# A change to a kernel

A Trainium2 kernel in Tile. Each change is traced through the code before it is run; then its result is given, and at the end why.

## The inputs

From the reference program:

~~~python
D_MODEL = 1024
BATCH = 1
SEQ = 512
DEPTH = 2
A_HEADS = 8
A_HEAD_DIM = 64
IDX_HEADS = 8
IDX_DIM = 64
TOPK_MAX = 256
B_HEADS = 8
Q_RANK = 256
KV_RANK = 128
NOPE_DIM = 64
ROPE_DIM = 32
V_DIM = 64
ROPE_THETA = 10000.0
NUM_BUCKETS = 32
MAX_DISTANCE = 128
D_FF = 2816
CONV_WIDTH = 3
Q_BLOCK = 128
LN_EPS = 1e-5
RMS_EPS = 1e-6
DEEPNORM_ALPHA = (2 * DEPTH) ** 0.25
DEEPNORM_BETA = (8 * DEPTH) ** -0.25
A_WIDTH = A_HEADS * A_HEAD_DIM
B_WIDTH = B_HEADS * V_DIM
SPLIT_SIZES = (A_WIDTH, A_WIDTH, A_WIDTH, IDX_HEADS * IDX_DIM, IDX_DIM, IDX_HEADS,
               Q_RANK, KV_RANK, ROPE_DIM, D_MODEL, D_MODEL)
IN_WIDTH = sum(SPLIT_SIZES)
CHUNK = 64
N_A_LAYERS = DEPTH // 2
N_B_LAYERS = DEPTH - N_A_LAYERS
RET_HEADS = 8
RET_QK_DIM = D_MODEL // RET_HEADS
RET_V_DIM = 2 * RET_QK_DIM
RET_QK_WIDTH = RET_HEADS * RET_QK_DIM
RET_WIDTH = RET_HEADS * RET_V_DIM
RET_IN_WIDTH = 2 * RET_QK_WIDTH + 2 * RET_WIDTH
DIFF_HEADS = 8
DIFF_V_DIM = 2 * DIFF_HEAD_DIM
EPS = 1e-6
def setup_inputs(seed=0):
    out = dict(first_inputs(seed))
    for name, value in second_inputs(seed + 1).items():
        if name != "x":
            out[name + "_2"] = value
    return out
def setup_inputs(seed=0):
    import zlib
    import numpy as np
    out = dict(_drawn_inputs(seed))
    spreads = {}
    factors = {'rel_bias': 8.0,
     'b_ada': 4.835,
     'q_norm_g': 8.0,
     'kv_norm_g': 8.0,
     'conv_b': 8.0,
     'kv_norm_2': 3.154,
     'lam_q2_2': 25.488,
     'lam_k2_2': 200.0,
     'sub_norm_b_2': 119.314,
     'lam_k1_2': 4.104}
    for name, (base, spread) in spreads.items():
        noise = np.random.default_rng([zlib.crc32(name.encode()), seed]).standard_normal(out[name].shape)
        drawn = base * np.exp(spread * noise) if base else spread * noise
        out[name] = jnp.asarray(drawn.astype(out[name].dtype))
    for name, factor in factors.items():
        out[name] = (out[name] * factor).astype(out[name].dtype)
    return out
~~~

## The kernel

This version passes the check below. Parts that the changes do not touch are left out, as marked.

~~~python
import math
from contextlib import ExitStack
import numpy as np
import concourse.bass as bass
import concourse.tile as tile
from concourse import mybir
from concourse._compat import with_exitstack
F32 = mybir.dt.float32
F32R = mybir.dt.float32r
I32 = mybir.dt.int32
BF16 = mybir.dt.bfloat16
AF = mybir.ActivationFunctionType
ALU = mybir.AluOpType
P = 128
S = 512
D = 1024
KD = D // P
NT = S // P
DEPTH = 2
HEADS = 8
D_FF = 2816
NF = D_FF // P
BUCKETS = 32
TOPK = 128
ALPHA = (2 * DEPTH) ** 0.25
LN_EPS = 1e-5
RMS_EPS = 1e-6
RAW, RING = 2, 3
NEG = -1e30
TAKEN = -1e38
LAMBDA_INIT = 0.8 - 0.6 * math.exp(-0.3 * (DEPTH - 1))
_VECS = [("c", KD)]
# ... lines 33 to 40 left out
NV = _o
def _t5_thresholds():
    n = np.arange(0, 512)
    ratio = np.log(np.maximum(n, 1) / 16.0) / math.log(8.0)
    bucket = np.where(n < 16, n, np.minimum(16 + np.floor(ratio * 16 + 1e-9).astype(np.int64), BUCKETS - 1))
    return [int(np.argmax(bucket >= b)) for b in range(BUCKETS)]
# ... lines 47 to 81 left out
def kernel_body(ctx: ExitStack, tc: tile.TileContext, A: dict, out: bass.AP, upto=99, probe=None):
    nc = tc.nc
    const = ctx.enter_context(tc.tile_pool(name="const", bufs=1))
    wp = ctx.enter_context(tc.tile_pool(name="wp", bufs=RING))
    big = ctx.enter_context(tc.tile_pool(name="big", bufs=8))
    mid = ctx.enter_context(tc.tile_pool(name="mid", bufs=1))
    tiny = ctx.enter_context(tc.tile_pool(name="tiny", bufs=24))
    psum = ctx.enter_context(tc.tile_pool(name="psum", bufs=2, space=bass.MemoryType.PSUM))
    dram = ctx.enter_context(tc.tile_pool(name="dram", bufs=1, space=bass.MemoryType.DRAM))
    count = [0]
    def nm(s):
        count[0] += 1
        return f"{s}_{count[0]}"
    slots = {"t": 20, "l": 5, "pT": 10, "d": 8, "ada": 4, "acc": 2}
    def m_t(shape=(P, S), dt=F32, tag="t"):
        return mid.tile(list(shape), dt, tag=tag, name=nm(tag), bufs=slots[tag])
    def d_t(shape=(P, S), dt=F32):
        return m_t(shape, dt, "d")
    def from_dram(src, n=S, tag="d"):
        t = m_t(tag=tag)
        nc.sync.dma_start(t[:, :n], src)
        return t[:, :n] if n < S else t
    def spill(t):
        d = dram.tile([P, S], F32, name=nm("keep"))
        nc.gpsimd.dma_start(d, t)
        return d
    def b_t(shape=(P, 4, S), dt=F32R):
        return big.tile(list(shape), dt, tag="b", name=nm("b"))
    banks = {"pj": 3, "lg": 2, "tr": 2, "po": 1}
    def ps_t(shape=(P, S), tag="pj"):
        return psum.tile(list(shape), F32, tag=tag, name=nm(tag), bufs=banks[tag])
    def all_banks():
        t = [ps_t(tag=tag) for tag in ("tr", "tr", "pj", "pj", "pj", "lg", "lg", "po")]
        return [t[2 * i:2 * i + 2] for i in range(NT)]
    class Feed:
        def __init__(self):
            self.q = []
        def add(self, *gens):
            self.q += gens
        def tick(self, n=1):
            while n and self.q:
                try:
                    next(self.q[0])
                    n -= 1
                except StopIteration:
                    self.q.pop(0)
        def until(self, done):
            while not done():
                assert self.q
                self.tick()
        def flush(self):
            while self.q:
                self.tick()
    bg = Feed()
    def s_t(shape):
        return tiny.tile(list(shape), F32, tag="s", name=nm("s"))
    act = nc.scalar.activation
    vts = nc.vector.tensor_scalar
    vtt = nc.vector.tensor_tensor
    stt = nc.vector.scalar_tensor_tensor
    def f(ap):
        return ap.bitcast(F32)
    def split_sb(src, hi, lo):
        act(hi, src, AF.Copy)
        vtt(lo, src, f(hi), op=ALU.subtract)
    def split_new(src, tag="t"):
        n = src.shape[-1]
        hi, lo = m_t(dt=F32R, tag=tag)[:, :n], m_t(dt=F32R, tag=tag)[:, :n]
        split_sb(src, hi, lo)
        return hi, lo
    def mm3(ps, parts, start=True, stop=True):
        n = 3 * len(parts)
        i = 0
        for a, b in ((0, 2), (0, 3), (1, 2)):
            for p in parts:
                nc.tensor.matmul(ps, lhsT=p[a], rhs=p[b], start=start and i == 0, stop=stop and i == n - 1)
                i += 1
    def wload(src, n=1024):
        raw = wp.tile([P, 1024], F32, tag="raw", name=nm("raw"), bufs=RAW)
        nc.sync.dma_start(raw[:, :n], src)
        hi = wp.tile([P, 1024], F32R, tag="hi", name=nm("hi"))
        lo = wp.tile([P, 1024], F32R, tag="lo", name=nm("lo"))
        split_sb(raw[:, :n], hi[:, :n], lo[:, :n])
        return hi, lo
    def proj_T(hT, w, n=P):
        ps = ps_t()
        mm3(ps[:n], [(w[0][:, k * n:(k + 1) * n], w[1][:, k * n:(k + 1) * n], hT[0][k // 4][:, k % 4, :],
                      hT[1][k // 4][:, k % 4, :]) for k in range(KD)])
        return ps
    def proj_g(hT, src, done):
        w, ps = wload(src), ps_t()
        for n, (a, b) in enumerate(((0, 0), (0, 1), (1, 0))):
            for k in range(KD):
                nc.tensor.matmul(ps, lhsT=w[a][:, k * P:(k + 1) * P], rhs=hT[b][k // 4][:, k % 4, :],
                                 start=n == 0 and k == 0, stop=n == 2 and k == KD - 1)
            yield
        done(ps)
    def cload(name, src, shape, dt=F32):
        t = const.tile(list(shape), dt, tag=name, name=name)
        nc.scalar.dma_start(t, src)
        return t
    ident = cload("ident", A["ident"], [P, P])
    vec = cload("vec", A["vec"], [P, NV])
    small = cload("small", A["small"], [P, 4])
    tri = cload("tri", A["tri"], [P, S])
    def V(name):
        o, w = VOFF[name]
        return vec[:, o:o + w]
    ones_f = const.tile([P, 2], F32, tag="ones_f", name="ones_f")
    nc.vector.memset(ones_f, 1.0)
    ones = const.tile([P, 2], F32R, tag="ones", name="ones")
    nc.vector.tensor_copy(ones, ones_f)
    mhalf = const.tile([P, 4], F32, tag="mhalf", name="mhalf")
    nc.vector.memset(mhalf, -0.5)
    def rows(src, n):
        return bass.AP(tensor=src.tensor, offset=src.offset, ap=[[0, P], [1, n]])
    def rsqrt(var, eps, n, mul=1.0):
        v = s_t([P, 4])
        vts(v[:, :n], var, mul, eps, op0=ALU.mult, op1=ALU.add)
        r = s_t([P, 4])
        nc.gpsimd.tensor_tensor(r[:, :n], v[:, :n], mhalf[:, :n], op=ALU.pow)
        return r
    silu_c = const.tile([P, KD], F32, tag="silu_c", name="silu_c")
    act(silu_c, V("c"), AF.Silu)
    mod = {}
    def mod_acc(l, i, early, out):
        acc = [m_t(tag="acc"), m_t(tag="acc")]
        for k in range(KD):
            src = A["w_ada"][l, k * P:(k + 1) * P, i * D:(i + 1) * D]
            if early:
                raw = wp.tile([P, 1024], F32, tag="raw", name=nm("raw"), bufs=RAW)
                nc.sync.dma_start(raw, src)
                part = [raw[:, q * S:(q + 1) * S] for q in range(2)]
            else:
                part = [m_t(tag="ada") for q in range(2)]
                for q in range(2):
                    nc.sync.dma_start(part[q], src[:, q * S:(q + 1) * S])
            for q in range(2):
                if k == 0:
                    vts(acc[q], part[q], silu_c[:, 0:1], None, op0=ALU.mult)
                else:
                    stt(acc[q], part[q], silu_c[:, k:k + 1], acc[q], op0=ALU.mult, op1=ALU.add)
            yield
        out += [split_new(t) for t in acc]
        yield
        yield
    def mod_cols(l, i, early=False):
        acc = []
        yield from mod_acc(l, i, early, acc)
        ps = ps_t([P, KD, 2])
        for k in range(KD):
            c = slice((k % 4) * P, (k % 4 + 1) * P)
            for a in range(2):
                nc.tensor.matmul(ps[:, k, :], lhsT=acc[k // 4][a][:, c], rhs=ones, start=a == 0, stop=a == 1)
        r = const.tile([P, KD], F32, tag=f"mod{i}", name=nm("mod"))
        vtt(r, ps[:, :, 0], V(f"b_ada{l}")[:, i * KD:(i + 1) * KD], op=ALU.add)
        mod[l, i] = r
    def mod_row(l, i, scale):
        acc = []
        yield from mod_acc(l, i, False, acc)
        d = dram.tile([1, D], F32, name=nm("row"))
        for q in range(2):
            brow = m_t(tag="ada")
            o = i * D + q * S
            nc.sync.dma_start(brow[0:1, :], A["b_ada"][l:l + 1, o:o + S])
            ps = ps_t()
            for a in range(2):
                nc.tensor.matmul(ps[0:2], lhsT=ones, rhs=acc[q][a], start=a == 0, stop=a == 1)
            g = m_t()
            vtt(g[0:1], ps[0:1], brow[0:1], op=ALU.add)
            vts(g[0:1], g[0:1], scale, None, op0=ALU.mult)
            nc.gpsimd.dma_start(d[0:1, q * S:(q + 1) * S], g[0:1])
        mod[l, i] = d[0]
    def to_T(z, tt, outs):
        for q in range(2):
            ps = ps_t([P, 4, P], "tr")
            for k in range(4):
                nc.tensor.transpose(ps[:, k, :], z[q][:, k * P:(k + 1) * P], ident)
            cols = slice(tt * P, (tt + 1) * P)
            for a, b, hT in outs:
                hf = m_t([P, 4, P], tag="l")
                for k in range(4):
                    c = q * 4 + k
                    if k % 2:
                        act(hf[:, k, :], ps[:, k, :], AF.Identity, scale=a[:, c:c + 1],
                            bias=0.0 if b is None else b[:, c:c + 1])
                    elif b is None:
                        vts(hf[:, k, :], ps[:, k, :], a[:, c:c + 1], None, op0=ALU.mult)
                    else:
                        vts(hf[:, k, :], ps[:, k, :], a[:, c:c + 1], b[:, c:c + 1], op0=ALU.mult, op1=ALU.add)
                split_sb(hf, hT[0][q][:, :, cols], hT[1][q][:, :, cols])
    def new_hT():
        return [b_t(), b_t()], [b_t(), b_t()]
    def position_tables():
        pI = m_t(dt=I32)
        nc.sync.dma_start(pI, rows(A["positions"], S))
        pf = m_t()
        nc.vector.tensor_copy(pf, pI)
        rI = m_t(dt=I32)
        vtt(rI, pI, pI[:, 0:1].to_broadcast([P, S]), op=ALU.subtract)
        rel = m_t()
        nc.vector.tensor_copy(rel, rI)
        ang = m_t()
        vts(ang, pf, small[:, 1:2], None, op0=ALU.mult)
        tabs = []
        big_ = 12582912.0
        c1, c2 = 6.28125, float(np.float32(0.00193500518798828125))
        c3 = float(np.float32(2 * math.pi - c1 - c2))
        for turn, add in ((0.25, math.pi / 2), (0.0, 0.0)):
            k = m_t()
            vts(k, ang, 1.0 / (2 * math.pi), turn, op0=ALU.mult, op1=ALU.add)
            vts(k, k, big_, None, op0=ALU.add)
            vts(k, k, -big_, None, op0=ALU.add)
            r = m_t()
            stt(r, k, -c1, ang, op0=ALU.mult, op1=ALU.add)
            stt(r, k, -c2, r, op0=ALU.mult, op1=ALU.add)
            stt(r, k, -c3, r, op0=ALU.mult, op1=ALU.add)
            vts(r, r, add, 3.1415925, op0=ALU.add, op1=ALU.min)
            vts(r, r, -3.1415925, None, op0=ALU.max)
            t = const.tile([P, S], F32, tag=f"rope{len(tabs)}", name=f"rope{len(tabs)}")
            act(t, r, AF.Sin)
            tabs.append(t)
        vts(tabs[1], tabs[1], small[:, 2:3], None, op0=ALU.mult)
        return rel, tabs[0], tabs[1]
    bias_d = dram.tile([HEADS, S, S], F32, name="bias_d")
    def rel_bias(rel):
        rb = V("relb")
        dl = s_t([P, 8])
        vtt(dl, rb[:, 0:8], rb[:, 8:16], op=ALU.subtract)
        vts(dl, dl, 8.0, None, op0=ALU.mult)
        dh, dr = [s_t([P, 8]).bitcast(F32R) for _ in range(2)]
        nc.vector.tensor_copy(dh, dl)
        vtt(dr, dl, f(dh), op=ALU.subtract)
        tabs = [m_t([P, 4, P], F32R) for _ in range(2)]
        zero = m_t([P, 4, P], tag="ada")
        nc.vector.memset(zero, 0.0)
        for t, d in zip(tabs, (dh, dr)):
            nc.vector.tensor_copy(t, zero)
            for g in range(4):
                for q in range(4):
                    c = g * 32 + q * 8
                    nc.vector.tensor_copy(t[q * 32:(q + 1) * 32, g, c:c + 8], f(d)[q * 32:(q + 1) * 32, :])
        thr = const.tile([P, P], F32, tag="thr", name="thr")
        for q in range(4):
            r = slice(q * 32, (q + 1) * 32)
            vts(thr[r], rel[r, q::4], small[r, 0:1], None, op0=ALU.subtract)
        for s in range(S // 16):
            n = (s // 8 + 1) * P
            ps = ps_t(tag="lg")
            for g in range(4):
                m = m_t(dt=F32R, tag="pT")
                vts(m[:, :n], rel[:, :n], thr[:, s * 4 + g:s * 4 + g + 1], None, op0=ALU.is_le)
                for i in range(2):
                    nc.tensor.matmul(ps[:, :n], lhsT=tabs[i][:, g, :], rhs=m[:, :n], start=g == 0 and i == 0,
                                     stop=g == 3 and i == 1)
            o = m_t(tag="ada")
            act(o[:, :n], ps[:, :n], AF.Copy)
            dst = bass.AP(tensor=bias_d.tensor, offset=bias_d.offset + s * 16 * S,
                          ap=[[S, 16], [S * S, HEADS], [1, n]])
            nc.gpsimd.dma_start(dst, o[:, :n])
            yield
    def softmax_rows(ps, mask, n, scale, l=None):
        l = m_t(tag="l") if l is None else l
        mx = s_t([P, 1])
        nc.vector.tensor_tensor_reduce(l[:, :n], ps[:, :n], mask, scale=-scale, scalar=3e38, op0=ALU.add,
                                       op1=ALU.min, accum_out=mx)
        sm = s_t([P, 1])
        act(l[:, :n], l[:, :n], AF.Exp, bias=mx, scale=-1.0, accum_out=sm)
        return l, sm
    def recip(x):
        r = s_t([P, 1])
        nc.vector.reciprocal(r, x)
        return r
    def new_pT(g):
        return [[m_t([P, 2, 256], F32R, "pT") for _ in range(2)] for _ in range(g + 1)]
    def p_to_T(p, i, pT):
        ps = ps_t([P, 4, P], "tr")
        for j in range(i + 1):
            nc.tensor.transpose(ps[:, j, :], p[:, j * P:(j + 1) * P], ident)
        c = slice((i % 2) * P, (i % 2 + 1) * P)
        for g in range(i // 2 + 1):
            m = min(2, i + 1 - 2 * g)
            hi, lo = [t[:, :m, c] for t in pT[g]]
            src = ps[:, 2 * g:2 * g + m, :]
            act(hi, src, AF.Copy)
            vtt(lo, src, f(hi), op=ALU.subtract)
    def attend(prep, vst, mask, scale, y, tick):
        units = [(h, i) for h in range(HEADS) for i in range(NT)]
        qk, soft, pT, po, masks = {0: prep(0)}, {}, {}, {}, {}
        for n in range(-2, len(units) + 6):
            if 0 <= n + 2 < len(units):
                masks[n + 2] = mask(*units[n + 2])
            if 0 <= n < len(units):
# ... lines 375 to 383 left out
                p, sm = softmax_rows(ps, m[0], w, scale, m[1])
                act(p[:, :w], p[:, :w], AF.Copy, scale=recip(sm))
                soft[n] = p
            if 0 <= n - 3 < len(units):
# ... lines 388 to 391 left out
            if 0 <= n - 5 < len(units) and units[n - 5][1] % 2:
                h, i = units[n - 5]
                g = i // 2
                if g == 0:
                    po[h] = ps_t(tag="po")
                w = pT.pop((h, g))
                for st in range(2 * g + 2):
                    o = P if st == 2 * g + 1 else 0
                    for a in range(2):
                        nc.tensor.matmul(po[h][:, g * 256 + o:(g + 1) * 256], lhsT=vst[h // 4][:, st, h % 4, :, :],
                                         rhs=w[st // 2][a][:, st % 2, o:], start=st == 0 and a == 0,
                                         stop=st == 2 * g + 1 and a == 1)
                if g == 1:
                    if h % 2 == 0:
                        y[h // 2] = m_t()
                    t = m_t(tag="l")
                    act(t[0:64], po[h][64:128], AF.Copy)
                    vtt(y[h // 2][(h % 2) * 64:(h % 2) * 64 + 64], po[h][0:64], t[0:64], op=ALU.add)
            if n >= 0:
                tick()
    def v_stack(vst, ps, tt):
        for g in range(2):
            src = ps[:, g * 256:(g + 1) * 256].rearrange("p (h d) -> p h d", h=4)
            act(vst[g][:, tt, :, 0, :], src, AF.Copy)
            vtt(vst[g][:, tt, :, 1, :], src, f(vst[g][:, tt, :, 0, :]), op=ALU.subtract)
    def new_vst():
        return [b_t([P, 4, 4, 2, 64]) for _ in range(2)]
    def mixer(l, hT, tabs):
        cosr, sinr = tabs
        if probe:
            probe("@misc", None)
        bg.tick(2)
        w = wload(A["w_in"][l, 0])
        ps = proj_T(hT, w)
        ik = m_t(dt=F32R), m_t(dt=F32R)
        for o in (0, 64):
            act(ik[0][o:o + 64], ps[0:64], AF.Copy)
            vtt(ik[1][o:o + 64], ps[0:64], f(ik[0][o:o + 64]), op=ALU.subtract)
        ms = m_t()
        act(ms[64:128], ps[64:128], AF.Copy)
        psw = ps_t([P, NT, 32], "tr")
        for tt in range(NT):
            nc.tensor.transpose(psw[:, tt, :], ms[64:96, tt * P:(tt + 1) * P], ident[64:96, 64:96])
        iw = const.tile([P, NT, 8], F32, tag="iw", name=nm("iw"))
        vts(iw, psw[:, :, 16:24], HEADS ** -0.5, None, op0=ALU.mult)
        t1, t2 = m_t(), m_t()
        vtt(t1[64:80], ms[64:80], cosr[64:80], op=ALU.mult)
        vtt(t2[64:80], ps[96:112], sinr[64:80], op=ALU.mult)
        vtt(t1[64:80], t1[64:80], t2[64:80], op=ALU.add)
# ... lines 441 to 443 left out
        vtt(t3[96:112], t3[96:112], t4[96:112], op=ALU.subtract)
        nc.sync.dma_start(t1[80:96], t3[96:112])
        krt = m_t(dt=F32R)
        kr = krt[0:32], krt[32:64]
        split_sb(t1[64:96], kr[0], kr[1])
        if probe:
            probe(f"kr{l}", f(kr[0]))
        def norm_T(psl, gname, width, tick):
            raw = []
            for ps in psl:
                r = m_t()
                act(r, ps, AF.Copy)
                raw.append(r)
            n = len(raw)
            rT = []
            ss = s_t([P, 4 * n])
            for i, r in enumerate(raw):
                ps = ps_t([P, NT, P], "tr")
                for tt in range(NT):
                    nc.tensor.transpose(ps[:, tt, :], r[:, tt * P:(tt + 1) * P], ident)
                o = m_t([P, NT, P])
                for tt in range(NT):
                    sq = m_t()
                    act(sq[:, :P], ps[:, tt, :], AF.Square, accum_out=ss[:, i * 4 + tt:i * 4 + tt + 1])
                act(o, ps, AF.Copy)
                rT.append(o)
                tick()
            tot = ss[:, 0:4]
            if n == 2:
# ... lines 473 to 476 left out
            for i, o in enumerate(rT):
                for tt in range(NT):
                    vts(o[:, tt, :], o[:, tt, :], rs[:, tt:tt + 1], None, op0=ALU.mult)
                ps = ps_t([P, NT, P], "tr")
                for tt in range(NT):
                    nc.tensor.transpose(ps[:, tt, :], o[:, tt, :], ident)
                g = V(gname)[:, i:i + 1]
                nf = m_t([P, NT, P])
                act(nf, ps, AF.Copy, scale=g)
                hi, lo = d_t(dt=F32R), d_t(dt=F32R)
                split_sb(nf.rearrange("p a b -> p (a b)"), hi, lo)
                res.append((hi, lo))
                tick()
            return res
        bg.tick(2)
        if probe:
            probe("@idx", None)
        sc = [None] + [m_t() for _ in range(3)]
        for j in range(4):
            bg.tick(3)
            w = wload(A["w_in"][l, 4 + j])
            ps = proj_T(hT, w)
            iq = m_t(dt=F32R), m_t(dt=F32R)
            act(iq[0], ps, AF.Copy)
            vtt(iq[1], ps, f(iq[0]), op=ALU.subtract)
            for h in (2 * j, 2 * j + 1):
                hr = slice((h % 2) * 64, (h % 2) * 64 + 64)
                for i in range(1, NT):
                    n = (i + 1) * P
                    c = slice(i * P, n)
                    ps = ps_t(tag="lg")
                    mm3(ps[:, :n], [(iq[0][hr, c], iq[1][hr, c], ik[0][hr, :n], ik[1][hr, :n])])
                    r = m_t()
                    act(r[:, :n], ps[:, :n], AF.Relu, scale=0.125)
                    if h == 0:
                        vts(sc[i][:, :n], r[:, :n], iw[:, i, 0:1], None, op0=ALU.mult)
                    else:
                        stt(sc[i][:, :n], r[:, :n], iw[:, i, h:h + 1], sc[i][:, :n], op0=ALU.mult, op1=ALU.add)
        sel = [tri[:, S - P:]]
        for i in range(1, NT):
            sel.append(const.tile([P, (i + 1) * P], BF16, tag=f"sel{i}", name=nm("sel")))
        def topk():
# ... lines 519 to 523 left out
            for _ in range(TOPK // 8):
                for i in range(1, NT):
# ... lines 526 to 528 left out
                    nc.vector.match_replace(sc[i][:, :n], m8, sc[i][:, :n], TAKEN)
                    yield
            for i in range(1, NT):
                n = (i + 1) * P
                vts(sel[i], sc[i][:, :n], 0.1 * TAKEN, NEG, op0=ALU.is_gt, op1=ALU.mult)
        feed = Feed()
        def gate(j, a, out):
            def done(ps):
                th = m_t()
                act(th, ps, AF.Tanh, scale=0.5)
                out[j] = spill(th)
            return proj_g(hT, A["w_in"][l, 20 + 2 * j + a], done)
        ta, tb = {}, {}
        feed.add(*[gate(j, 0, ta) for j in range(KD)])
        top = Feed()
        top.add(topk())
        def tick_t():
            top.tick(6)
            feed.tick(3)
        if probe:
            probe("@norm", None)
        w = wload(A["w_in"][l, 1])
        psk = proj_T(hT, w)
        psq = []
        for c in (2, 3):
            bg.tick(2)
            top.tick(3)
            w = wload(A["w_in"][l, c])
            psq.append(proj_T(hT, w))
        ckv = norm_T([psk], f"kvn{l}", 128, tick_t)[0]
        cq = norm_T(psq, f"qn{l}", 256, tick_t)
        if probe:
            probe(f"ckv{l}", f(ckv[0]))
            probe(f"cq{l}", f(cq[0][0]))
        while feed.q or top.q:
            tick_t()
        if probe:
            probe("@mla", None)
        yb = {}
        wv = wload(A["w_uv"][l], S)
        vst = new_vst()
        for tt in range(NT):
            ps = ps_t()
            c = slice(tt * P, (tt + 1) * P)
            mm3(ps, [(ckv[0][:, c], ckv[1][:, c], wv[0][:, :S], wv[1][:, :S])])
            v_stack(vst, ps, tt)
        wr = [wload(A["w_uqr"][l, a], S) for a in range(2)]
        qr = []
        for g in range(2):
            pss = []
            for o in range(2):
                ps = ps_t()
                c = slice((o * 2 + g) * P, (o * 2 + g + 1) * P)
                mm3(ps, [(wr[a][0][:, c], wr[a][1][:, c], cq[a][0], cq[a][1]) for a in range(2)])
                pss.append(ps)
            t, u = m_t(), m_t(tag="l")
            vtt(t, pss[0], cosr, op=ALU.mult)
            vtt(u, pss[1], sinr, op=ALU.mult)
            vtt(t, t, u, op=ALU.add)
            qr.append(t)
        nope = {}
        def prep_b(h):
            j, o = divmod(h, 2)
            if o == 0:
                w = split_new(from_dram(A["w_nope"][l, j], 384))
                for b in range(2):
                    ps = ps_t()
                    if b:
                        mm3(ps, [(w[0][:, (a + 1) * P:(a + 2) * P], w[1][:, (a + 1) * P:(a + 2) * P], cq[a][0], cq[a][1])
                                 for a in range(2)])
                    else:
                        mm3(ps, [(w[0][:, :P], w[1][:, :P], ckv[0], ckv[1])])
                    t = m_t()
                    act(t, ps, AF.Copy)
                    nope[b] = t
            r = slice(o * 64, o * 64 + 64)
            k = m_t(dt=F32R), m_t(dt=F32R)
            split_sb(nope[0][r], k[0][0:64], k[1][0:64])
# ... lines 607 to 632 left out
        def qk_a(j):
            qka[j] = []
            for a in range(2):
                def done(ps):
                    t = m_t(dt=F32R), m_t(dt=F32R)
                    act(t[0], ps, AF.Copy)
                    vtt(t[1], ps, f(t[0]), op=ALU.subtract)
                    qka[j].append(t)
                yield from proj_g(hT, A["w_in"][l, 8 + 2 * j + a], done)
# ... lines 642 to 648 left out
        def branch(a, y, done):
            hi, lo = b_t(), b_t()
            for j in range(4):
                split_sb(y[j], hi[:, j, :], lo[:, j, :])
            for jj in range(4):
                w = wload(A["w_branch"][l, a, jj])
                for j in range(2):
                    ps = ps_t()
                    mm3(ps, [(w[0][:, (j * 4 + k) * P:(j * 4 + k + 1) * P], w[1][:, (j * 4 + k) * P:(j * 4 + k + 1) * P],
                              hi[:, k, :], lo[:, k, :]) for k in range(4)])
                    done(2 * jj + j, ps)
                    yield
        ya = {}
        mb = {}
        def done_b(j, ps):
            th = from_dram(tb[j], tag="t")
            stt(th, th, 1.0, ps, op0=ALU.add, op1=ALU.mult)
            mb[j] = spill(th)
        feed.add(qk_a(1), qk_a(2), qk_a(3), branch(1, yb, done_b))
        bg.add(mod_row(l, 2, 0.5), mod_cols(l, 3), mod_cols(l, 4))
        def prep_a(h):
            j, o = divmod(h, 2)
            feed.until(lambda: len(qka.get(j, [])) == 2)
            hr = slice(o * 64, o * 64 + 64)
            return [(t[0][hr], t[1][hr]) for t in qka[j]]
        def mask_a(h, i):
            n = (i + 1) * P
            b = d_t()[:, :n]
            nc.scalar.dma_start(b, bias_d[h, i * P:n, :n])
            nc.gpsimd.tensor_tensor(b[:, :n], b[:, :n], sel[i], op=ALU.add)
            return b[:, :n], b
        def tick_a():
            feed.tick(1)
            bg.tick(1)
# ... lines 683 to 690 left out
        def done_a(j, ps):
            th, m = from_dram(ta[j]), from_dram(mb[j])
            stt(th, th, 1.0, ps, op0=ALU.add, op1=ALU.mult)
            vtt(th, th, m, op=ALU.add)
            split_sb(th, merged[j // 4 * 2][:, j % 4, :], merged[j // 4 * 2 + 1][:, j % 4, :])
        for _ in branch(0, ya, done_a):
            pass
        return [(merged[j // 4 * 2][:, j % 4, :], merged[j // 4 * 2 + 1][:, j % 4, :]) for j in range(KD)]
    def bcast_row(src):
        return [from_dram(rows(src[q * S:(q + 1) * S], S)) for q in range(2)]
    def residual(xo, y, gB):
        r = []
        for q in range(2):
            x = from_dram(xo[q])
            t = m_t()
            vtt(t, y[q], gB[q], op=ALU.mult)
            stt(t, x, ALPHA, t, op0=ALU.mult, op1=ALU.add)
            r.append(t)
        return r
    def layer_norm(t, eps=LN_EPS):
        st = s_t([P, 2, 6])
        for q in range(2):
            nc.vector.bn_stats(st[:, q, :], t[q])
        mv = s_t([P, 2])
        nc.vector.bn_aggr(mv, st)
        r = rsqrt(mv[:, 1:2], eps, 1)
        nm_ = s_t([P, 1])
        stt(nm_, mv[:, 0:1], -1.0, r[:, 0:1], op0=ALU.mult, op1=ALU.mult)
        for q in range(2):
            act(t[q], t[q], AF.Identity, scale=r[:, 0:1], bias=nm_)
    def gain_shift(z, gB, bB):
        for q in range(2):
            nc.gpsimd.tensor_tensor(z[q], z[q], gB[q], op=ALU.mult)
            nc.gpsimd.tensor_tensor(z[q], z[q], bB[q], op=ALU.add)
    def affine(l, which, sh, sc):
        g, b = V(f"{which}_g{l}"), V(f"{which}_b{l}")
        a = const.tile([P, KD], F32, tag="aff_a", name=nm("aff_a"), bufs=2)
        c = const.tile([P, KD], F32, tag="aff_b", name=nm("aff_b"), bufs=2)
        stt(a, sc, 1.0, g, op0=ALU.add, op1=ALU.mult)
        stt(c, sc, 1.0, b, op0=ALU.add, op1=ALU.mult)
        vtt(c, c, sh, op=ALU.add)
        return a, c
    def out_proj(lhs, src, nk, consume, tail=3):
        pss = all_banks()
        def go_(k, x, w, tt):
            c = slice(tt * P, (tt + 1) * P)
            for n, (a, b) in enumerate(((0, 0), (0, 1), (1, 0))):
                for q in range(2):
                    nc.tensor.matmul(pss[tt][q], lhsT=x[a][:, c], rhs=w[b][:, q * S:(q + 1) * S],
                                     start=k == 0 and n == 0, stop=k == nk - 1 and n == 2)
        for k in range(nk - tail):
            w, x = wload(src(k)), lhs(k)
            for tt in range(NT):
                go_(k, x, w, tt)
        ops = [(k, lhs(k), wload(src(k))) for k in range(nk - tail, nk)]
        for tt in range(NT):
            for k, x, w in ops:
                go_(k, x, w, tt)
            consume(tt, pss[tt])
    def rms_scale(z, x):
        ss = s_t([P, 2])
        for q in range(2):
            act(m_t(), x[q], AF.Square, accum_out=ss[:, q:q + 1])
        tot = s_t([P, 1])
        vtt(tot, ss[:, 0:1], ss[:, 1:2], op=ALU.add)
        r = rsqrt(tot, RMS_EPS, 1, mul=1.0 / D)
        for q in range(2):
            vts(z[q], x[q], r[:, 0:1], None, op0=ALU.mult)
    xr = [[A["x"][tt * P:(tt + 1) * P, q * S:(q + 1) * S] for q in range(2)] for tt in range(NT)]
    if probe:
        probe("@mod0", None)
    rel, cosr, sinr = position_tables()
    bg.add(mod_cols(0, 1, True), mod_cols(0, 0, True))
    bg.flush()
    sc1, sh1 = mod[0, 1], mod[0, 0]
    a0 = const.tile([P, KD], F32, tag="a0", name="a0")
    vts(a0, sc1, 1.0, None, op0=ALU.add)
    hT = new_hT()
    bg.add(rel_bias(rel))
    bg.tick(12)
    for tt in range(NT):
        to_T([from_dram(t) for t in xr[tt]], tt, [(a0, sh1, hT)])
    if probe:
        probe("hT", f(hT[0][0][:, 0, :]))
        probe("cosr", cosr)
        probe("sinr", sinr)
    if upto <= 0:
        return
    for l in range(DEPTH):
        merged = mixer(l, hT, (cosr, sinr))
        if probe:
            probe(f"merged{l}", f(merged[0][0]))
        if upto <= 1:
            return
        if probe:
            probe("@wout", None)
        g1, sh2, sc2 = mod[l, 2], mod[l, 3], mod[l, 4]
        a, b = affine(l, "ln1", sh2, sc2)
        gT, gB, bB = bcast_row(g1), bcast_row(A["ln_rows"][l, 0]), bcast_row(A["ln_rows"][l, 1])
        new = [None] * NT
        hT = new_hT()
        def mixed(tt, ps):
            z = residual(xr[tt], ps, gT)
            layer_norm(z)
            to_T(z, tt, [(a, b, hT)])
            gain_shift(z, gB, bB)
            new[tt] = [spill(t) for t in z]
        out_proj(lambda k: merged[k], lambda k: A["w_out"][l, k * P:(k + 1) * P], KD, mixed)
        xr = new
        if probe:
            probe(f"x1_{l}", xr[0][0])
        aT = [t[:, k, :] for t in [b_t(dt=F32) for _ in range(4)] for k in range(4)] + [m_t() for _ in range(NF - 16)]
        cw, cb = V(f"cw{l}"), V(f"cb{l}")
        bg.add(mod_row(l, 5, 1.0))
        if l + 1 < DEPTH:
            bg.add(mod_cols(l + 1, 0), mod_cols(l + 1, 1))
        if probe:
            probe("@up", None)
        for j in range(NF):
            uu = []
            for a_ in range(2):
                bg.tick()
                ps = proj_T(hT, wload(A["w_up"][l, 2 * j + a_]))
                c = 2 * j + a_
                u = m_t(tag="l")
                act(u, ps, AF.Identity, scale=cw[:, 3 * c + 2:3 * c + 3], bias=cb[:, c:c + 1])
                for d in (1, 2):
                    stt(u[:, d:], ps[:, :S - d], cw[:, 3 * c + 2 - d:3 * c + 3 - d], u[:, d:], op0=ALU.mult,
                        op1=ALU.add)
                uu.append(u)
            act(uu[0], uu[0], AF.Silu)
            vtt(aT[j], uu[0], uu[1], op=ALU.mult)
        if probe:
            probe(f"aT{l}", aT[0])
        bg.flush()
        g2 = mod[l, 5]
        if l + 1 < DEPTH:
            sh1, sc1 = mod[l + 1, 0], mod[l + 1, 1]
        if probe:
            probe("@down", None)
        last = l + 1 == DEPTH
        if not last:
            a, b = affine(l, "ln2", sh1, sc1)
        gT, gB, bB = bcast_row(g2), bcast_row(A["ln_rows"][l, 2]), bcast_row(A["ln_rows"][l, 3])
        new = [None] * NT
        hT = new_hT()
        def fed(tt, ps):
            z = residual(xr[tt], ps, gT)
            layer_norm(z)
            if not last:
                to_T(z, tt, [(a, b, hT)])
            gain_shift(z, gB, bB)
            new[tt] = [spill(t) for t in z]
            if last:
                rms_scale(z, z)
                to_T(z, tt, [(V("pre0"), None, hT)])
        out_proj(lambda k: split_new(aT[k], "pT"), lambda k: A["w_down"][l, k * P:(k + 1) * P], NF, fed)
        xr = new
        if probe:
            probe(f"x2_{l}", xr[0][0])
        if upto <= 2 + l:
            return
    def rope_split(ps, cos, sin, half):
        t1, t2 = m_t(tag="acc"), m_t(tag="ada")
        vtt(t1, ps, cos, op=ALU.mult)
        for o in range(0, P, 2 * half):
            vtt(t2[o:o + half], ps[o + half:o + 2 * half], sin[o:o + half], op=ALU.mult)
            vtt(t2[o + half:o + 2 * half], ps[o:o + half], sin[o + half:o + 2 * half], op=ALU.mult)
        vtt(t1, t1, t2, op=ALU.add)
        hi, lo = m_t(dt=F32R), m_t(dt=F32R)
        split_sb(t1, hi, lo)
        return hi, lo
    cos2 = [const.tile([P, S], F32, tag=f"rope{i}", name=nm("rope2")) for i in range(2)]
    for i in range(2):
        nc.sync.dma_start(cos2[i], A["rope2"][i])
    if probe:
        probe("@ret", None)
    goT = []
    for h in range(HEADS):
        qk = [rope_split(proj_T(hT, wload(A["w_in_a"][h, a])), cos2[0], cos2[1], 64) for a in range(2)]
        vh = [(m_t([P, 2, 256], F32R), m_t([P, 2, 256], F32R)) for _ in range(2)]
        sg = [m_t([P, 2, 256]) for _ in range(2)]
        for which in range(2):
            pv = [ps_t([P, 2, 256]) for _ in range(2)]
            ws = [wload(A["w_in_a"][h, 2 + 2 * which + kk]) for kk in range(2)]
            for tt in range(NT):
                c = slice(tt * P, (tt + 1) * P)
                for kk in range(2):
                    mm3(pv[tt // 2][:, tt % 2, :],
                        [(hT[0][kk][:, k, c], hT[1][kk][:, k, c], ws[kk][0][:, k * 256:(k + 1) * 256],
                          ws[kk][1][:, k * 256:(k + 1) * 256]) for k in range(4)], start=kk == 0, stop=kk == 1)
            for g in range(2):
                if which == 0:
                    act(vh[g][0], pv[g], AF.Copy)
                    vtt(vh[g][1], pv[g], f(vh[g][0]), op=ALU.subtract)
                else:
                    act(sg[g], pv[g], AF.Silu)
        dec = from_dram(A["decay"][h])
        sT = b_t(), b_t()
        for j in range(NT):
            n = S - j * P
            ps = ps_t(tag="lg")
            c = slice(j * P, (j + 1) * P)
            mm3(ps[:, :n], [(qk[1][0][:, c], qk[1][1][:, c], qk[0][0][:, j * P:], qk[0][1][:, j * P:])])
            t = m_t()
            vtt(t[:, :n], ps[:, :n], dec[:, :n], op=ALU.mult)
            split_sb(t[:, :n], sT[0][:, j, j * P:], sT[1][:, j, j * P:])
        po = [ps_t([P, 2, 256], t) for t in ("po", "lg")]
        mv = s_t([P, NT, 2])
        for i in range(NT):
            c = slice(i * P, (i + 1) * P)
            o = po[i // 2][:, i % 2, :]
            mm3(o, [(sT[0][:, j, c], sT[1][:, j, c], vh[j // 2][0][:, j % 2, :], vh[j // 2][1][:, j % 2, :])
                    for j in range(i + 1)])
            st = s_t([P, 6])
            nc.vector.bn_stats(st, o)
            nc.vector.bn_aggr(mv[:, i, :], st)
        r = rsqrt(mv[:, :, 1], RMS_EPS, 4)
        pst = [ps_t(tag="tr"), ps_t(tag="tr")]
        for g in range(2):
            t = m_t([P, 2, 256])
# ... lines 912 to 940 left out
    if probe:
        probe("@outa", None)
    hk, hq = new_hT(), new_hT()
    new = [None] * NT
    def between(tt, z):
        new[tt] = [spill(t) for t in z]
        y = [m_t(), m_t()]
        rms_scale(y, z)
        to_T(y, tt, [(V("kvnorm"), None, hk), (V("pre1"), None, hq)])
    normed_out(lambda k: split_new(from_dram(goT[k]), "pT"), lambda k: A["w_out_a"][k * P:(k + 1) * P], 16,
               A["post"][0], between)
    xr = new
    if probe:
        probe("x3", xr[0][0])
    if upto <= 4:
        return
    if probe:
        probe("@diff", None)
    cos3 = [const.tile([P, S], F32, tag=f"rope{i}", name=nm("rope3")) for i in range(2)]
    for i in range(2):
        nc.sync.dma_start(cos3[i], A["rope2"][2 + i])
    blk = const.tile([P, S], F32, tag="tri", name="blk")
    nc.sync.dma_start(blk, A["blk"])
    lamb = m_t([P, 4, 64])
    nc.sync.dma_start(lamb.rearrange("p a d -> p (a d)"), rows(A["lam"], 256))
    pr = m_t([P, 2, 64])
    vtt(pr, lamb[:, 0::2, :], lamb[:, 1::2, :], op=ALU.mult)
    sm = s_t([P, 2])
    nc.vector.tensor_reduce(sm, pr, axis=mybir.AxisListType.X, op=ALU.add)
    ex = s_t([P, 2])
    act(ex, sm, AF.Exp)
    nlam = const.tile([P, 1], F32, tag="lam", name="nlam")
    stt(nlam, ex[:, 1:2], -LAMBDA_INIT, ex[:, 0:1], op0=ALU.add, op1=ALU.subtract)
    subg = const.tile([P, 1], F32, tag="subg", name="subg")
    vts(subg, V("sub"), 0.5 * (1.0 - LAMBDA_INIT), None, op0=ALU.mult)
    go, ready = {}, {}
    def prep_d(h):
        k, q, gt, v = [], [], m_t(), []
        yield from proj_g(hk, A["w_b"][h, 0], lambda ps: k.extend(rope_split(ps, cos3[0], cos3[1], 32)))
        vT = m_t(tag="acc")
        yield from proj_g(hk, A["w_b"][h, 1], lambda ps: act(vT, ps, AF.Copy))
        ps = ps_t([P, NT, P], "tr")
        for tt in range(NT):
            nc.tensor.transpose(ps[:, tt, :], vT[:, tt * P:(tt + 1) * P], ident)
        for g in range(2):
            t = m_t([P, 2, 2, P], F32R)
            act(t[:, :, 0, :], ps[:, 2 * g:2 * g + 2, :], AF.Copy)
            vtt(t[:, :, 1, :], ps[:, 2 * g:2 * g + 2, :], f(t[:, :, 0, :]), op=ALU.subtract)
            v.append(t)
        yield from proj_g(hq, A["w_b"][h, 2], lambda ps: q.extend(rope_split(ps, cos3[0], cos3[1], 32)))
        def gate(ps):
            act(gt, ps, AF.Tanh, scale=0.5)
            stt(gt, gt, 1.0, ps, op0=ALU.add, op1=ALU.mult)
        yield from proj_g(hq, A["w_b"][h, 3], gate)
        ready[h] = k, q, v, gt
    def rows_d(h, i):
        k, q, _, _ = ready[h]
        n = (i + 1) * P
        c = slice(i * P, n)
        pp = []
        for a in range(2):
            hr = slice(a * 64, a * 64 + 64)
            ps = ps_t(tag="lg")
            mm3(ps[:, :n], [(q[0][hr, c], q[1][hr, c], k[0][hr, :n], k[1][hr, :n])])
            pp.append(softmax_rows(ps, blk[:, S - n:], n, 0.125))
        (p0, s0), (p1, s1) = pp
        nc.vector.reciprocal(state[h][0][:, i:i + 1], s0)
        cf = s_t([P, 1])
        stt(cf, recip(s1), nlam, s0, op0=ALU.mult, op1=ALU.mult)
        stt(p0[:, :n], p1[:, :n], cf, p0[:, :n], op0=ALU.mult, op1=ALU.add)
        return p0
    def values_d(h, g, w):
        v, o, ss = ready[h][2], state[h][1], state[h][2]
        ps = ps_t([P, 2, 2, P], "po")
        for i in (2 * g, 2 * g + 1):
            for j in range(i + 1):
                for a in range(2):
                    nc.tensor.matmul(ps[:, i % 2], lhsT=w[j // 2][a][:, j % 2, (i % 2) * P:(i % 2 + 1) * P],
                                     rhs=v[j // 2][:, j % 2], start=j == 0 and a == 0, stop=j == i and a == 1)
        t = m_t([P, 2, P], tag="ada")
# ... lines 1021 to 1027 left out
        vtt(ss, ss, r0, op=ALU.mult)
        vtt(ss, ss, r0, op=ALU.mult)
        r = rsqrt(ss, RMS_EPS, NT, mul=1.0 / P)
        vtt(r, r, r0, op=ALU.mult)
        ps = ps_t([P, NT, P], "tr")
# ... lines 1033 to 1062 left out
    def store(tt, z):
        for q in range(2):
            nc.sync.dma_start(out[tt * P:(tt + 1) * P, q * S:(q + 1) * S], z[q])
# ... lines 1066 to 1068 left out
_IN_W = [512, 512, 512, 512, 64, 8, 256, 128, 32, D, D]
def _cols(w, cols):
    w = w[:, cols]
    return np.ascontiguousarray(w.reshape(-1, P, w.shape[1]).transpose(1, 0, 2).reshape(P, -1))
def _layout(x):
# ... lines 1074 to 1086 left out
        part = [_cols(w, t) for t in tiles]
# ... lines 1088 to 1134 left out
    def col(v):
        return np.ascontiguousarray(v.reshape(-1, P).T)
# ... lines 1137 to 1148 left out
    vec["relb"] = np.tile(np.concatenate([rb, np.concatenate([np.zeros((1, HEADS), rb.dtype), rb[:-1]])], axis=1),
# ... lines 1150 to 1153 left out
def kernel(**inputs):
# ... lines 1155 to 1160 left out
    for name, a in laid.items():
        arrays[f"in_{name}_dram"] = a
        aps[name] = nc.dram_tensor(f"in_{name}_dram", a.shape, mybir.dt.from_np(a.dtype), kind="ExternalInput").ap()
    out = nc.dram_tensor("out_0_dram", (S, D), F32, kind="ExternalOutput").ap()
# ... lines 1165 to 1169 left out
~~~

## The check

Each version is built for the chip and then run in the instruction-level simulator with its race detector on. The run must end, and the outputs must be finite and agree with the reference within bounds. A version can fail by a data race, a semaphore race, a deadlock, NaN or inf, wrong values, a read of memory that it has not written, or a refusal by the build. The simulator fills memory that was never written with NaN and refuses most reads of bytes that still belong to an earlier tile. Tile gives a tile its slot at its first write; tiles of one tag take their slots in the order in which the code first writes them, while other ready work may be reordered; a deadlock over slots is found when the kernel is built.

## Change 1, to the kernel above

~~~diff
--- before.py
+++ after.py
@@ -176,6 +176,16 @@
                                  start=n == 0 and k == 0, stop=n == 2 and k == KD - 1)
             yield
         done(ps)
+    def proj_first(hT, srcs, by_k=False):
+        ws, pss = [wload(src) for src in srcs], [ps_t() for _ in srcs]
+        for g in range(2):
+            for w, ps in zip(ws, pss):
+                t = slice(0, S) if by_k else slice(g * 256, (g + 1) * 256)
+                ks = range(4 * g, 4 * g + 4) if by_k else range(KD)
+                mm3(ps[:, t], [(w[0][:, k * P:(k + 1) * P], w[1][:, k * P:(k + 1) * P], hT[0][k // 4][:, k % 4, t],
+                                hT[1][k // 4][:, k % 4, t]) for k in ks],
+                    start=not by_k or g == 0, stop=not by_k or g == 1)
+        return pss
     def cload(name, src, shape, dt=F32):
         t = const.tile(list(shape), dt, tag=name, name=name)
         nc.scalar.dma_start(t, src)
@@ -204,18 +214,13 @@
     silu_c = const.tile([P, KD], F32, tag="silu_c", name="silu_c")
     act(silu_c, V("c"), AF.Silu)
     mod = {}
-    def mod_acc(l, i, early, out):
+    def mod_acc(l, i, out):
         acc = [m_t(tag="acc"), m_t(tag="acc")]
         for k in range(KD):
             src = A["w_ada"][l, k * P:(k + 1) * P, i * D:(i + 1) * D]
-            if early:
-                raw = wp.tile([P, 1024], F32, tag="raw", name=nm("raw"), bufs=RAW)
-                nc.sync.dma_start(raw, src)
-                part = [raw[:, q * S:(q + 1) * S] for q in range(2)]
-            else:
-                part = [m_t(tag="ada") for q in range(2)]
-                for q in range(2):
-                    nc.sync.dma_start(part[q], src[:, q * S:(q + 1) * S])
+            part = [m_t(tag="ada") for q in range(2)]
+            for q in range(2):
+                nc.sync.dma_start(part[q], src[:, q * S:(q + 1) * S])
             for q in range(2):
                 if k == 0:
                     vts(acc[q], part[q], silu_c[:, 0:1], None, op0=ALU.mult)
@@ -225,20 +230,22 @@
         out += [split_new(t) for t in acc]
         yield
         yield
-    def mod_cols(l, i, early=False):
-        acc = []
-        yield from mod_acc(l, i, early, acc)
-        ps = ps_t([P, KD, 2])
-        for k in range(KD):
+    def col_sums(ps, acc):
+        for k in range(ps.shape[1]):
             c = slice((k % 4) * P, (k % 4 + 1) * P)
             for a in range(2):
                 nc.tensor.matmul(ps[:, k, :], lhsT=acc[k // 4][a][:, c], rhs=ones, start=a == 0, stop=a == 1)
+    def mod_cols(l, i):
+        acc = []
+        yield from mod_acc(l, i, acc)
+        ps = ps_t([P, KD, 2])
+        col_sums(ps, acc)
         r = const.tile([P, KD], F32, tag=f"mod{i}", name=nm("mod"))
         vtt(r, ps[:, :, 0], V(f"b_ada{l}")[:, i * KD:(i + 1) * KD], op=ALU.add)
         mod[l, i] = r
     def mod_row(l, i, scale):
         acc = []
-        yield from mod_acc(l, i, False, acc)
+        yield from mod_acc(l, i, acc)
         d = dram.tile([1, D], F32, name=nm("row"))
         for q in range(2):
             brow = m_t(tag="ada")
@@ -421,8 +428,7 @@
         if probe:
             probe("@misc", None)
         bg.tick(2)
-        w = wload(A["w_in"][l, 0])
-        ps = proj_T(hT, w)
+        ps, *ps_iq = proj_first(hT, [A["w_in"][l, c] for c in (0, 4, 5)], by_k=l == 0)
         ik = m_t(dt=F32R), m_t(dt=F32R)
         for o in (0, 64):
             act(ik[0][o:o + 64], ps[0:64], AF.Copy)
@@ -494,8 +500,7 @@
         sc = [None] + [m_t() for _ in range(3)]
         for j in range(4):
             bg.tick(3)
-            w = wload(A["w_in"][l, 4 + j])
-            ps = proj_T(hT, w)
+            ps = ps_iq[j] if j < 2 else proj_T(hT, wload(A["w_in"][l, 4 + j]))
             iq = m_t(dt=F32R), m_t(dt=F32R)
             act(iq[0], ps, AF.Copy)
             vtt(iq[1], ps, f(iq[0]), op=ALU.subtract)
@@ -760,16 +765,55 @@
     if probe:
         probe("@mod0", None)
     rel, cosr, sinr = position_tables()
-    bg.add(mod_cols(0, 1, True), mod_cols(0, 0, True))
-    bg.flush()
-    sc1, sh1 = mod[0, 1], mod[0, 0]
-    a0 = const.tile([P, KD], F32, tag="a0", name="a0")
-    vts(a0, sc1, 1.0, None, op0=ALU.add)
+    xin = []
+    for g in range(2):
+        t = b_t([P, 2, D], F32)
+        nc.sync.dma_start(t, A["x"][g * 256:(g + 1) * 256].rearrange("(j p) c -> p j c", p=P))
+        xin.append(t)
+    bg.add(rel_bias(rel))
+    xT = [b_t(dt=F32) for _ in range(2)]
+    for tt in range(NT):
+        for q in range(2):
+            ps = ps_t([P, 4, P], "tr")
+            for k in range(4):
+                c = q * S + k * P
+                nc.tensor.transpose(ps[:, k, :], xin[tt // 2][:, tt % 2, c:c + P], ident)
+            act(xT[q][:, :, tt * P:(tt + 1) * P], ps, AF.Copy)
+    w0 = []
+    for q in range(2):
+        acc = wp.tile([P, 2, S], F32, tag="hi", name=nm("acc"))
+        for kk in range(4):
+            t = b_t([P, 2, 2, S], F32)
+            for j in range(2):
+                k = 2 * kk + j
+                src = A["w_ada"][0, k * P:(k + 1) * P, 0:2 * D].rearrange("p (s h c) -> p s h c", s=2, h=2)
+                nc.sync.dma_start(t[:, j], src[:, :, q, :])
+                if k == 0:
+                    vts(acc, t[:, j], silu_c[:, 0:1], None, op0=ALU.mult)
+                else:
+                    stt(acc, t[:, j], silu_c[:, k:k + 1], acc, op0=ALU.mult, op1=ALU.add)
+        w0.append(acc)
+    ab = []
+    for q in range(2):
+        hi = wp.tile([P, 2, S], F32R, tag="hi", name=nm("acc_hi"))
+        lo = wp.tile([P, 2, S], F32R, tag="lo", name=nm("acc_lo"))
+        split_sb(w0[q], hi, lo)
+        ps = ps_t([P, 8, 2])
+        col_sums(ps, [(hi[:, i, :], lo[:, i, :]) for i in range(2)])
+        t = const.tile([P, 2, 4], F32, tag=f"ab{q}", name=nm("ab"))
+        for i in range(2):
+            vtt(t[:, i, :], ps[:, 4 * i:4 * i + 4, 0], V("b_ada0")[:, i * KD + 4 * q:i * KD + 4 * q + 4], op=ALU.add)
+        vts(t[:, 1, :], t[:, 1, :], 1.0, None, op0=ALU.add)
+        ab.append(t)
     hT = new_hT()
-    bg.add(rel_bias(rel))
-    bg.tick(12)
-    for tt in range(NT):
-        to_T([from_dram(t) for t in xr[tt]], tt, [(a0, sh1, hT)])
+    for q in range(2):
+        for k in range(4):
+            x = xT[q][:, k, :]
+            if k % 2:
+                act(x, x, AF.Identity, scale=ab[q][:, 1, k:k + 1], bias=ab[q][:, 0, k:k + 1])
+            else:
+                vts(x, x, ab[q][:, 1, k:k + 1], ab[q][:, 0, k:k + 1], op0=ALU.mult, op1=ALU.add)
+            split_sb(x, hT[0][q][:, k, :], hT[1][q][:, k, :])
     if probe:
         probe("hT", f(hT[0][0][:, 0, :]))
         probe("cosr", cosr)
@@ -806,12 +850,13 @@
             bg.add(mod_cols(l + 1, 0), mod_cols(l + 1, 1))
         if probe:
             probe("@up", None)
+        first = proj_first(hT, [A["w_up"][l, c] for c in range(3)])
         for j in range(NF):
             uu = []
             for a_ in range(2):
                 bg.tick()
-                ps = proj_T(hT, wload(A["w_up"][l, 2 * j + a_]))
                 c = 2 * j + a_
+                ps = first[c] if c < 3 else proj_T(hT, wload(A["w_up"][l, c]))
                 u = m_t(tag="l")
                 act(u, ps, AF.Identity, scale=cw[:, 3 * c + 2:3 * c + 3], bias=cb[:, c:c + 1])
                 for d in (1, 2):
@@ -867,7 +912,8 @@
         probe("@ret", None)
     goT = []
     for h in range(HEADS):
-        qk = [rope_split(proj_T(hT, wload(A["w_in_a"][h, a])), cos2[0], cos2[1], 64) for a in range(2)]
+        pqk = proj_first(hT, [A["w_in_a"][h, a] for a in range(2)])
+        qk = [rope_split(ps, cos2[0], cos2[1], 64) for ps in pqk]
         vh = [(m_t([P, 2, 256], F32R), m_t([P, 2, 256], F32R)) for _ in range(2)]
         sg = [m_t([P, 2, 256]) for _ in range(2)]
         for which in range(2):
@@ -976,9 +1022,14 @@
     go, ready = {}, {}
     def prep_d(h):
         k, q, gt, v = [], [], m_t(), []
-        yield from proj_g(hk, A["w_b"][h, 0], lambda ps: k.extend(rope_split(ps, cos3[0], cos3[1], 32)))
         vT = m_t(tag="acc")
-        yield from proj_g(hk, A["w_b"][h, 1], lambda ps: act(vT, ps, AF.Copy))
+        if h == 0:
+            pss = proj_first(hk, [A["w_b"][0, a] for a in range(2)])
+            k.extend(rope_split(pss[0], cos3[0], cos3[1], 32))
+            act(vT, pss[1], AF.Copy)
+        else:
+            yield from proj_g(hk, A["w_b"][h, 0], lambda ps: k.extend(rope_split(ps, cos3[0], cos3[1], 32)))
+            yield from proj_g(hk, A["w_b"][h, 1], lambda ps: act(vT, ps, AF.Copy))
         ps = ps_t([P, NT, P], "tr")
         for tt in range(NT):
             nc.tensor.transpose(ps[:, tt, :], vT[:, tt * P:(tt + 1) * P], ident)
~~~

### Trace

1. The diff in order.
   - `proj_first` is new. It takes up to three weights (`wp` tags `raw`, `hi`, `lo`) and up to three `pj` banks, and runs either by column halves or by k halves.
   - `mod_acc` loses `early` and always stages through `ada`. `col_sums` is factored out of `mod_cols`.
   - The mixer computes chunks 0, 4 and 5 of `w_in` together, and `ps_iq` holds two banks until the index loop.
   - The prologue now loads x in two `b` tiles and transposes into two `b` tiles. It streams eight `b` tiles of `w_ada`, accumulates in two `hi` tiles, and makes `ab0` and `ab1`. `bg.flush()` and `bg.tick(12)` are gone.
   - The up projection, the retention q/k and `prep_d(0)` use `proj_first`.

2. PSUM flags, column form. `mm3(ps[:, t], ..., start=True, stop=True)` runs with t = 0:256, then 256:512. Does the second start damage the first half? The Trainium skill's PSUM page says a first matmul clears bits over the whole 2 KiB bank, not data. Columns 0:256 have had all 24 matmuls by then, and no later matmul adds to them. They keep their sums.

3. PSUM flags, k form (layer 0). At g=0, `start=True, stop=False` over k=0..3. At g=1, `start=False, stop=True` over k=4..7. Between them only the other two banks are written, so the bits of this bank stay set and g=1 adds. All 24 products are present once.

4. Weight slots. Three `wload` calls need three `hi` and three `lo`, which equals RING=3. `raw` has 2, and the third raw waits for `split_sb` of the first, which depends on no matmul of the same `proj_first` call. In the up loop the fourth `wload` waits on the last matmuls of `first[0]`, already issued. No cycle.

5. `pj` banks in the mixer. `ps`, `ps_iq[0]` and `ps_iq[1]` fill all three. Does anything ask for `pj` before j=1 reads the last? `psw` is `tr`, the index scores are `lg`, and `rel_bias` uses `ps_t(tag="lg")`. In layer 1 `bg` was emptied by `bg.flush()` after the up loop, so its ticks do nothing. The next `pj` is `proj_T` at j=2, after both banks are read.

6. `pj` in the up loop. The `bg` ticks for c=0, 1, 2 are the k=0, 1, 2 steps of `mod_acc`, which touch `ada` and `acc` only. The first PSUM use comes after eight k yields and two more. In retention two banks are held, and `pv` takes the third and then waits for `rope_split`, issued earlier. In `prep_d(0)` the two banks are drained before the generator's next `pj`.

7. `b` tags, eight slots of 8 KiB. `[P, 2, D]`, `[P, 4, S]` and `[P, 2, 2, S]` in F32 are each 8192 bytes per partition. xin takes 2, xT 2, then `w_ada` tiles 4. The fifth `w_ada` tile needs xin[0] or an earlier `w_ada` tile to end, and both end on transposes or `stt` already issued. The four hT tiles join two live xT tiles, six in all.

8. `hi` in the prologue. w0[0] and w0[1] hold two and the hi of q=0 holds the third. The hi of q=1 waits for w0[0], whose last reader is the `split_sb` of q=0. The accumulators and the split tiles are 1024 floats, the size of the tag.

9. `w_ada` indices. `"p (s h c) -> p s h c"` on 2048 columns has c=512, and `src[:, :, q, :]` is [128, 2, 512], matching `t[:, j]`. For q=1, i=1, k=3 the column is 1024 + 512 + 384, and the bias column is `8 + 4 + 3` = 15, which is the same 128 group. `col_sums` with `ps.shape[1]` = 8 takes acc[k // 4] = i. Index 0 is shift and 1 is scale, `+1.0` is on index 1, and `scale=ab[q][:, 1]`, `bias=ab[q][:, 0]` agree with the old `a0`, `sh1`.

10. x indices. Tile g row (j p) is token g*256 + j*128 + p, and `xin[tt // 2][:, tt % 2, c:c + P]` is token tile tt. Each transpose fills `ps[:, k, :]`, and `act` copies it to the tt columns of `xT[q]`. All 4 × 2 copies cover xT before `act(x, x)` and `vts(x, x)`. Operands are SBUF F32 with [P, 1] scalars, legal on both engines, and hT is written whole.

11. Removed waits. `mod[0, 0]` and `mod[0, 1]` are no longer set. Readers: layer 0 uses `mod[l, 2]`, 3, 4, 5 and `mod[l + 1, 0]`, 1, all still added. `xr` still names `A["x"]` for the residual.

12. The removed `bg.tick(12)`: is `bias_d` still written before `mask_a` reads it? `rel_bias` yields 32 times, 16 rows each. Before, the printed ticks were 12 + 2 + 2 + 4×3 + 2×2 = 32, finishing before `@mla`. Now they are 20, so rows 0 to 319 are written by then. `attend` reads `bias_d[0, 256:384]` at n=0, when unit 2's mask is made, ahead of that trip's `tick()`. Rows 320 to 383 would be missing if no tick fell in between.

13. What runs in between? A whole `attend` for the second branch, with its own tick function, stands in lines 607 to 632 or 642 to 648, which are left out, and so is the call for `mask_a`. A body with about 38 calls, one `bg` step each, would supply the 12 missing steps, and a flush would too. The printed lines neither show nor exclude it, so this stays open. Were the steps absent, the read would meet NaN fill in `bias_d`.

14. The same shift keeps `rel` and two `tabs` in tag `t` (20 slots) longer, into `norm_T` and perhaps the second branch. Near `norm_T`, counted: these 3, `sc` 3, `krt` 1, two raws, two o, one or two sq, nf and th, about 14. That leaves room. Beyond that the live set lies partly in the left-out lines of `prep_b`.

15. `prep_d(0)` ordering: `vT` takes its `acc` slot at its first write, after `rope_split` has used `acc` for t1. Two slots exist and t1 ends in `split_sb`, so no wait closes on itself. `ready[0]` is set after two fewer blocks of yields, and nothing printed counts them.

16. Weighing. Flags, banks, slots, indices and formula all hold. The riskiest access is `nc.scalar.dma_start(b, bias_d[h, i * P:n, :n])`. The printed ticks reach 20 of 32, and the rest must come from the left-out second-branch attend. No printed line proves a fault, because `bg` keeps `rel_bias` first in its queue for any tick there. The forecast is a narrow pass, with NaN from unwritten bias rows as the main alternative and a slot deadlock over `t` behind it.

Verdict before the run: it passes the check (chance of passing: 54 in 100).

### Result

The version produced NaN or inf.

~~~text
NonfiniteError: bias_d_91 has 24576 nan elements, 50%
~~~

## Trying a fix

Step 12 found it. In `bias_d_91`, 24576 NaN at 50% fit a 128 × 384 read of `bias_d[h, 256:384, :384]` with 64 rows unwritten: rows 320 to 383, left by 20 of 32 steps. The twelve must run before `attend`; `rel_bias(rel)` is already queued in the prologue.

~~~diff
--- before.py
+++ after.py
@@ -772,4 +772,5 @@
         xin.append(t)
     bg.add(rel_bias(rel))
+    bg.tick(12)
     xT = [b_t(dt=F32) for _ in range(2)]
     for tt in range(NT):
~~~

Twelve steps plus the twenty printed in the mixer give 32, so every row of `bias_d` is written before the first mask read. The steps use `lg`, `pT`, `ada` and two `t` tables, none of which the new prologue holds in its `b`, `hi` and `lo` tiles, so a slot deadlock is unlikely. The mixer returns to its earlier tick schedule. A wrong value or race in the other `proj_first` uses, hidden behind the NaN, is the remaining risk. Chance of passing: 88 in 100.

The patched version passed the check.

The run confirms that the twelve steps were what `bias_d` lacked, and the NaN is gone; the patched version was not run on a chip. The patch cures the fault, since the rows are now written before they are read. It gives up one part of the change: `bg.tick(12)` stands in the prologue again, traced ahead of the x transposes. The printed code also allows those ticks after the transposes or just before `@mla`.

## Why change 1 failed

The rule comes from the code and the message: a generator's writes exist only for the steps ticked before the read is traced, and here the unwritten rows of `bias_d` read as NaN. In the passing kernel the removed prologue ticks and the mixer's ticks together made up exactly the steps of `for s in range(S // 16)`.

A chip would be harmed too: by the code, these rows are read before anything in this run writes them, so whatever HBM held would enter the scores.

The trace in hindsight. Step 12 had the fault in hand, and steps 13 and 16 let it go. Step 12 gave both tick counts and the missing rows. Step 13 then supposed that a body of "about 38 calls, one `bg` step each, would supply the 12 missing steps", and step 16 turned that possibility into "a narrow pass". Step 16 also wrote that the rest "must come from the left-out second-branch attend", which is false: 24576 NaN elements are 64 rows of 384, so exactly 20 steps had run when the read was made, and the left-out lines supplied none.

What the printed code offered against it: the old budget was exactly `S // 16`, so the passing version needed no later tick. After the `for c in (2, 3)` loop, whose `bg.tick(2)` calls are already in the 20, no printed line steps `bg` before the first reads through `mask_a`; `tick_t` steps only `top` and `feed`. A required write that loses its only visible supplier should weigh as a fault.

The slot deadlock over `t`, left as a second possibility in steps 14 and 16, was not reported. Such a deadlock is found when the kernel is built, and this version got as far as the simulator.

To carry over. When a change removes ticks of a background generator whose output a later read needs, count its yields against the ticks left before the first read. If the old count was exactly enough, look for a tick or a flush that supplies the missing steps before that read, and do not assume one in left-out lines.
